# Layer-1 attention gate moved from TensorE row batches to VectorE dot pieces, with the modulation prefetch schedule re-timed

A Trainium2 kernel in raw Bass, reviewed for correctness before it was run.

## The reference

~~~python
import math
import jax, jax.numpy as jnp
from jax import lax
import numpy as np
D_MODEL = 1024
BATCH = 1
SEQ = 256
DEPTH = 2
N_MIXERS = 2
N_POOL_LAYERS = (DEPTH + 1) // 2
N_MOBA_LAYERS = DEPTH // 2
POOL_WINDOWS = (2, 4, 8, 16)
N_POOL_GROUPS = len(POOL_WINDOWS)
POOL_GROUP = D_MODEL // N_POOL_GROUPS
HEAD_DIM = 64
N_HEADS = D_MODEL // HEAD_DIM
MOBA_BLOCK = 256
MOBA_TOPK = 3
Q_CHUNK = 128
NUM_BUCKETS = 32
MAX_DISTANCE = 1024
D_FF = 4 * D_MODEL
EPS = 1e-6
def rmsnorm(x, g):
    xf = x.astype(jnp.float32)
    y = xf * lax.rsqrt(jnp.mean(xf * xf, axis=-1, keepdims=True) + EPS)
    return (y * g.astype(jnp.float32)).astype(x.dtype)
def modulate(h, shift, scale):
    return h * (1 + scale[:, None, :]) + shift[:, None, :]
def t5_bucket(dist):
    max_exact = NUM_BUCKETS // 2
    nf = jnp.maximum(dist, 1).astype(jnp.float32)
    large = max_exact + (jnp.log(nf / max_exact) / math.log(MAX_DISTANCE / max_exact)
                         * (NUM_BUCKETS - max_exact)).astype(jnp.int32)
    large = jnp.minimum(large, NUM_BUCKETS - 1)
    return jnp.where(dist < max_exact, dist, large)
def pool_mixer(h, w_pool, pool_scale):
    B, S, D = h.shape
    hf = h.astype(jnp.float32)
    cs = jnp.concatenate([jnp.zeros((B, 1, D), jnp.float32), jnp.cumsum(hf, axis=1)], axis=1)
    t = jnp.arange(S)
    groups = []
    for g, w in enumerate(POOL_WINDOWS):
        sl = slice(g * POOL_GROUP, (g + 1) * POOL_GROUP)
        cs_g = cs[:, :, sl]
        lo = jnp.maximum(t + 1 - w, 0)
        win_sum = cs_g[:, 1:] - jnp.take(cs_g, lo, axis=1)
        cnt = jnp.minimum(t + 1, w).astype(jnp.float32)[None, :, None]
        groups.append(win_sum / cnt - hf[:, :, sl])
    pooled = jnp.stack(groups, axis=2)
    y = jnp.einsum('bsgi,gio->bsgo', pooled, w_pool.astype(jnp.float32)).reshape(B, S, D)
    return (y * pool_scale.astype(jnp.float32)).astype(h.dtype)
def moba_attention(h, w_qkv, w_o, rel_bias):
    B, S, D = h.shape
    H, Dh, BL = N_HEADS, HEAD_DIM, MOBA_BLOCK
    qkv = h @ w_qkv
    q, k, v = jnp.split(qkv, 3, axis=-1)
    q = q.reshape(B, S, H, Dh).transpose(0, 2, 1, 3)
    k = k.reshape(B, S, H, Dh).transpose(0, 2, 1, 3)
    v = v.reshape(B, S, H, Dh).transpose(0, 2, 1, 3)
    nb = -(-S // BL)
    pad = nb * BL - S
    kb = jnp.pad(k, ((0, 0), (0, 0), (0, pad), (0, 0))).reshape(B, H, nb, BL, Dh)
    vb = jnp.pad(v, ((0, 0), (0, 0), (0, pad), (0, 0))).reshape(B, H, nb, BL, Dh)
    kmean = jnp.mean(kb.astype(jnp.float32), axis=3)
    top = min(MOBA_TOPK, nb - 1)
    scale = HEAD_DIM ** -0.5
    rb = rel_bias.astype(jnp.float32)
    rbT = rb.T
    bi = jnp.arange(B)[:, None, None]
    hi = jnp.arange(H)[None, :, None]
    hi4 = jnp.arange(H)[None, :, None, None]
    n_chunks = S // Q_CHUNK
    def chunk_fn(ci):
        s0 = ci * Q_CHUNK
        qf = lax.dynamic_slice_in_dim(q, s0, Q_CHUNK, axis=2).astype(jnp.float32)
        tq = s0 + jnp.arange(Q_CHUNK)
        own = s0 // BL
        k_own = lax.dynamic_index_in_dim(kb, own, axis=2, keepdims=False)
        v_own = lax.dynamic_index_in_dim(vb, own, axis=2, keepdims=False)
        dist_own = tq[:, None] - (own * BL + jnp.arange(BL))[None, :]
        bias_own = rb[t5_bucket(jnp.maximum(dist_own, 0))].transpose(2, 0, 1)[None]
        logit_own = jnp.einsum('bhqd,bhkd->bhqk', qf, k_own.astype(jnp.float32)) * scale + bias_own
        logit_own = jnp.where((dist_own >= 0)[None, None], logit_own, -jnp.inf)
        logits = []
        sel = []
        if top > 0:
            gate = jnp.einsum('bhqd,bhnd->bhqn', qf, kmean)
            past = jnp.arange(nb) < own
            gate = jnp.where(past[None, None, None], gate, -jnp.inf)
            _, idx = lax.top_k(gate, top)
            for r in range(top):
                idx_r = idx[..., r]
                k_sel = kb[bi, hi, idx_r]
                kpos = idx_r[..., None] * BL + jnp.arange(BL)
                dist = tq[None, None, :, None] - kpos
                bias_r = rbT[hi4, t5_bucket(jnp.maximum(dist, 0))]
                lg = jnp.einsum('bhqd,bhqkd->bhqk', qf, k_sel.astype(jnp.float32)) * scale + bias_r
                lg = jnp.where((idx_r < own)[..., None], lg, -jnp.inf)
                logits.append(lg)
                sel.append(idx_r)
        logits.append(logit_own)
        p = jax.nn.softmax(jnp.concatenate(logits, axis=-1), axis=-1)
        out = jnp.einsum('bhqk,bhkd->bhqd', p[..., top * BL:], v_own.astype(jnp.float32))
        for r in range(top):
            v_sel = vb[bi, hi, sel[r]]
            out = out + jnp.einsum('bhqk,bhqkd->bhqd', p[..., r * BL:(r + 1) * BL],
                                   v_sel.astype(jnp.float32))
        return out.astype(h.dtype)
    o = lax.map(chunk_fn, jnp.arange(n_chunks))
    o = o.transpose(1, 0, 3, 2, 4).reshape(B, S, D)
    return o @ w_o
def squared_relu_mlp(h, w_up, w_down):
    a = jax.nn.relu(h @ w_up)
    return (a * a) @ w_down
def first_inputs(seed: int = 0) -> dict:
    key = jax.random.key(seed)
    ks = jax.random.split(key, 16)
    f32 = jnp.float32
    D = D_MODEL
    nrm = lambda k, shape, s: jax.random.normal(k, shape, f32) * s
    return {
        "x": nrm(ks[0], (BATCH, SEQ, D), 1.0),
        "c": nrm(ks[1], (BATCH, D), 1.0),
        "rel_bias": nrm(ks[2], (NUM_BUCKETS, N_HEADS), 0.5),
        "w_mod": nrm(ks[3], (DEPTH, D, 6 * D), 0.5 * D ** -0.5),
        "b_mod": nrm(ks[4], (DEPTH, 6 * D), 0.02),
        "norm_mix": 1.0 + nrm(ks[5], (DEPTH, D), 0.02),
        "norm_mlp": 1.0 + nrm(ks[6], (DEPTH, D), 0.02),
        "w_pool": nrm(ks[7], (N_POOL_LAYERS, N_POOL_GROUPS, POOL_GROUP, POOL_GROUP), POOL_GROUP ** -0.5),
        "pool_scale": 1.0 + nrm(ks[8], (N_POOL_LAYERS, D), 0.05),
        "w_qkv": nrm(ks[9], (N_MOBA_LAYERS, D, 3 * D), D ** -0.5),
        "w_o": nrm(ks[10], (N_MOBA_LAYERS, D, D), D ** -0.5),
        "w_up": nrm(ks[11], (DEPTH, D, D_FF), D ** -0.5),
        "w_down": nrm(ks[12], (DEPTH, D_FF, D), D_FF ** -0.5),
        "norm_final": 1.0 + nrm(ks[13], (D,), 0.02),
    }
def first_block(x, c, rel_bias, w_mod, b_mod, norm_mix, norm_mlp, w_pool, pool_scale,
              w_qkv, w_o, w_up, w_down, norm_final):
    c_act = jax.nn.silu(c)
    for i in range(DEPTH):
        mod = c_act @ w_mod[i] + b_mod[i]
        sh1, sc1, g1, sh2, sc2, g2 = jnp.split(mod, 6, axis=-1)
        h = modulate(rmsnorm(x, norm_mix[i]), sh1, sc1)
        if i % N_MIXERS == 0:
            y = pool_mixer(h, w_pool[i // N_MIXERS], pool_scale[i // N_MIXERS])
        else:
            y = moba_attention(h, w_qkv[i // N_MIXERS], w_o[i // N_MIXERS], rel_bias)
        x = x + g1[:, None, :] * y
        h = modulate(rmsnorm(x, norm_mlp[i]), sh2, sc2)
        x = x + g2[:, None, :] * squared_relu_mlp(h, w_up[i], w_down[i])
    return rmsnorm(x, norm_final)
DEPTH_2 = 1
D_CONV = 1024
CONV_K = 31
D_RNN = 1280
LRU_HEADS = 16
LRU_BLOCK = D_RNN // LRU_HEADS
LRU_CONV_K = 4
LRU_C = 8.0
D_FF_2 = ((int(math.ceil(8 * D_MODEL / 3)) + 255) // 256) * 256
IN_SPLITS = (2 * D_CONV, D_RNN, D_RNN, D_MODEL, D_MODEL)
D_IN = sum(IN_SPLITS)
def rmsnorm_2(x, g):
    xf = x.astype(jnp.float32)
    y = xf * lax.rsqrt(jnp.mean(xf * xf, axis=-1, keepdims=True) + EPS)
    return (y * g.astype(jnp.float32)).astype(x.dtype)
def layernorm(x, g, b):
    xf = x.astype(jnp.float32)
    mu = jnp.mean(xf, axis=-1, keepdims=True)
    xc = xf - mu
    var = jnp.mean(xc * xc, axis=-1, keepdims=True)
    y = xc * lax.rsqrt(var + EPS) * g.astype(jnp.float32) + b.astype(jnp.float32)
    return y.astype(x.dtype)
def causal_depthwise_conv(u, w, b):
    k, c = w.shape
    u_pad = jnp.pad(u, ((0, 0), (k - 1, 0), (0, 0)))
    y = lax.conv_general_dilated(
        u_pad, w[:, None, :].astype(u.dtype), window_strides=(1,), padding='VALID',
        dimension_numbers=('NWC', 'WIO', 'NWC'), feature_group_count=c)
    return y + b.astype(u.dtype)
def _linear_recurrence_combine(left, right):
    a1, b1 = left
    a2, b2 = right
    return a1 * a2, a2 * b1 + b2
def rg_lru(xb, wa, ba, wx, bx, lam):
    bsz, s, d = xb.shape
    xf = xb.astype(jnp.float32)
    xh = xf.reshape(bsz, s, LRU_HEADS, LRU_BLOCK)
    r = jax.nn.sigmoid(jnp.einsum('bshi,hij->bshj', xh, wa.astype(jnp.float32)).reshape(bsz, s, d)
                       + ba.astype(jnp.float32))
    i = jax.nn.sigmoid(jnp.einsum('bshi,hij->bshj', xh, wx.astype(jnp.float32)).reshape(bsz, s, d)
                       + bx.astype(jnp.float32))
    log_a = -LRU_C * r * jax.nn.softplus(-lam.astype(jnp.float32))
    a = jnp.exp(log_a)
    mult = jnp.sqrt(-jnp.expm1(2.0 * log_a))
    bterm = mult * (i * xf)
    _, h = lax.associative_scan(_linear_recurrence_combine, (a, bterm), axis=1)
    return h.astype(xb.dtype)
def second_inputs(seed: int = 0) -> dict:
    key = jax.random.key(seed)
    ks = jax.random.split(key, 32)
    f32 = jnp.float32
    L = DEPTH_2
    def nrm(k, shape, fan_in, scale=1.0):
        return jax.random.normal(k, shape, f32) * (scale * fan_in ** -0.5)
    def small(k, shape, s=0.02):
        return jax.random.normal(k, shape, f32) * s
    x = jax.random.normal(ks[0], (BATCH, SEQ, D_MODEL), f32)
    a0 = jax.random.uniform(ks[16], (L, D_RNN), f32, 0.9, 0.999)
    lru_lambda = jnp.log(a0) - jnp.log1p(-a0)
    return {
        "x": x,
        "norm1_g": 1.0 + small(ks[1], (L, D_MODEL)),
        "w_in": nrm(ks[2], (L, D_MODEL, D_IN), D_MODEL),
        "b_in": small(ks[3], (L, D_IN)),
        "conv_dw_w": nrm(ks[4], (L, CONV_K, D_CONV), CONV_K),
        "conv_dw_b": small(ks[5], (L, D_CONV)),
        "conv_ln_g": 1.0 + small(ks[6], (L, D_CONV)),
        "conv_ln_b": small(ks[7], (L, D_CONV)),
        "conv_w_out": nrm(ks[8], (L, D_CONV, D_MODEL), D_CONV),
        "conv_b_out": small(ks[9], (L, D_MODEL)),
        "lru_conv_w": nrm(ks[10], (L, LRU_CONV_K, D_RNN), LRU_CONV_K),
        "lru_conv_b": small(ks[11], (L, D_RNN)),
        "lru_wa": nrm(ks[12], (L, LRU_HEADS, LRU_BLOCK, LRU_BLOCK), LRU_BLOCK),
        "lru_ba": small(ks[13], (L, D_RNN)),
        "lru_wx": nrm(ks[14], (L, LRU_HEADS, LRU_BLOCK, LRU_BLOCK), LRU_BLOCK),
        "lru_bx": small(ks[15], (L, D_RNN)),
        "lru_lambda": lru_lambda,
        "lru_w_out": nrm(ks[17], (L, D_RNN, D_MODEL), D_RNN),
        "w_mix_out": nrm(ks[18], (L, D_MODEL, D_MODEL), D_MODEL),
        "norm2_g": 1.0 + small(ks[19], (L, D_MODEL)),
        "ffn_w1": nrm(ks[20], (L, D_MODEL, D_FF_2), D_MODEL),
        "ffn_w3": nrm(ks[21], (L, D_MODEL, D_FF_2), D_MODEL),
        "ffn_w2": nrm(ks[22], (L, D_FF_2, D_MODEL), D_FF_2),
        "norm_f_g": 1.0 + small(ks[23], (D_MODEL,)),
    }
def second_block(x, norm1_g, w_in, b_in, conv_dw_w, conv_dw_b, conv_ln_g, conv_ln_b,
              conv_w_out, conv_b_out, lru_conv_w, lru_conv_b, lru_wa, lru_ba, lru_wx,
              lru_bx, lru_lambda, lru_w_out, w_mix_out, norm2_g, ffn_w1, ffn_w3, ffn_w2,
              norm_f_g):
    split_idx = list(np.cumsum(IN_SPLITS)[:-1])
    for l in range(DEPTH_2):
        h = rmsnorm_2(x, norm1_g[l])
        z = h @ w_in[l] + b_in[l]
        z_glu, z_rx, z_rg, z_ga, z_gb = jnp.split(z, split_idx, axis=-1)
        u = z_glu[..., :D_CONV] * jax.nn.sigmoid(z_glu[..., D_CONV:])
        u = causal_depthwise_conv(u, conv_dw_w[l], conv_dw_b[l])
        u = jax.nn.silu(layernorm(u, conv_ln_g[l], conv_ln_b[l]))
        y_a = u @ conv_w_out[l] + conv_b_out[l]
        xb = causal_depthwise_conv(z_rx, lru_conv_w[l], lru_conv_b[l])
        hb = rg_lru(xb, lru_wa[l], lru_ba[l], lru_wx[l], lru_bx[l], lru_lambda[l])
        y_b = (hb * jax.nn.gelu(z_rg, approximate=True)) @ lru_w_out[l]
        m = jax.nn.sigmoid(z_ga) * y_a + jax.nn.sigmoid(z_gb) * y_b
        x = x + m @ w_mix_out[l]
        h = rmsnorm_2(x, norm2_g[l])
        x = x + (jax.nn.silu(h @ ffn_w1[l]) * (h @ ffn_w3[l])) @ ffn_w2[l]
    return rmsnorm_2(x, norm_f_g)
def setup_inputs(seed=0):
    out = dict(first_inputs(seed))
    for name, value in second_inputs(seed + 1).items():
        if name != "x":
            out[name + "_2"] = value
    return out
def reference(
    x, c, rel_bias, w_mod, b_mod, norm_mix, norm_mlp, w_pool, pool_scale, w_qkv, w_o, w_up,
    w_down, norm_final, norm1_g_2, w_in_2, b_in_2, conv_dw_w_2, conv_dw_b_2, conv_ln_g_2,
    conv_ln_b_2, conv_w_out_2, conv_b_out_2, lru_conv_w_2, lru_conv_b_2, lru_wa_2, lru_ba_2,
    lru_wx_2, lru_bx_2, lru_lambda_2, lru_w_out_2, w_mix_out_2, norm2_g_2, ffn_w1_2, ffn_w3_2,
    ffn_w2_2, norm_f_g_2,
):
    x = first_block(
        x, c, rel_bias, w_mod, b_mod, norm_mix, norm_mlp, w_pool, pool_scale, w_qkv, w_o, w_up,
        w_down, norm_final,
    )
    return second_block(
        x, norm1_g_2, w_in_2, b_in_2, conv_dw_w_2, conv_dw_b_2, conv_ln_g_2, conv_ln_b_2,
        conv_w_out_2, conv_b_out_2, lru_conv_w_2, lru_conv_b_2, lru_wa_2, lru_ba_2, lru_wx_2,
        lru_bx_2, lru_lambda_2, lru_w_out_2, w_mix_out_2, norm2_g_2, ffn_w1_2, ffn_w3_2,
        ffn_w2_2, norm_f_g_2,
    )
_drawn_inputs = setup_inputs
def setup_inputs(seed=0):
    import zlib
    import numpy as np
    out = dict(_drawn_inputs(seed))
    spreads = {}
    factors = {'norm_mix': 7.384,
     'norm_mlp': 3.835,
     'pool_scale': 3.608,
     'norm1_g_2': 4.959,
     'b_in_2': 3.388,
     'conv_dw_b_2': 12.495,
     'conv_ln_g_2': 142.965,
     'conv_ln_b_2': 132.477,
     'conv_b_out_2': 92.867,
     'lru_conv_b_2': 12.586,
     'lru_ba_2': 55.546,
     'lru_bx_2': 46.045,
     'norm2_g_2': 17.816,
     'norm_f_g_2': 23.239}
    for name, (base, spread) in spreads.items():
        noise = np.random.default_rng([zlib.crc32(name.encode()), seed]).standard_normal(out[name].shape)
        drawn = base * np.exp(spread * noise) if base else spread * noise
        out[name] = __import__('jax').numpy.asarray(drawn.astype(out[name].dtype))
    for name, factor in factors.items():
        out[name] = (out[name] * factor).astype(out[name].dtype)
    return out
~~~

## The kernel before

This version passed the check below.

Parts that the change does not touch are left out, as marked.

~~~python
from contextlib import ExitStack, contextmanager
import math
import numpy as np
import concourse.bass as bass
from concourse import mybir
ALU = mybir.AluOpType
ACT = mybir.ActivationFunctionType
AX = mybir.AxisListType
F32 = mybir.dt.float32
F32R = mybir.dt.float32r
P = 128
SEQ = 256
D = 1024
DC = D // P
FFC = 4 * D // P
RC = 1280 // P
F2C = 2816 // P
HEADS, HD = 16, 64
EPS = 1e-6
WINDOWS = (2, 4, 8, 16)
TAPS, RTAPS = 31, 4
UT = 8
PAIR = 2 * UT * P
RAW = 4
HL = 4
LINE, HALF = 128, 16
ROW = 288
HI_LEAD = 4
LO_LEAD = 3
PHASES = [("pool", 2, 8), ("up0", 32, 32), ("down0", 32, 8), ("qkv", 24, 24), ("o", 8, 8),
          ("up1", 32, 32), ("down1", 32, 8), ("glu", 16, 16), ("rx", 10, 10), ("rg", 10, 10),
          ("gates", 8, 20), ("gb", 8, 8), ("ga", 8, 8), ("lru", 10, 8), ("conv", 8, 8),
          ("mix", 8, 8), ("ffn", 44, 44), ("w2", 22, 8)]
GLU_SPLIT = 8
WHOLE = ("rg", "gb", "ga", "lru")
ACT_READS = ("rg", "gates", "gb", "ga")
U0, B0, T0, A0, NATIVE = {}, {}, {}, {}, set()
def _phases():
    units = tiles = by_vector = by_scalar = turned = 0
    for name, u, t in PHASES:
        U0[name], B0[name], T0[name], A0[name] = units, tiles + turned, by_vector, by_scalar
        if name == "glu":
            B0[name], turned = tiles + 2, 2
            NATIVE.update(range(units + GLU_SPLIT, units + u))
        if name in WHOLE:
            NATIVE.update(range(units, units + u))
        units, tiles = units + u, tiles + t
        if name in ACT_READS:
# ... lines 49 to 52 left out
N_UNITS = _phases()
N_PAIRS = N_UNITS // 2
def slot_user(u):
    return max(n for n in range(u) if n not in NATIVE and n % HL == u % HL)
def splits(u):
    return u + 1 - sum(n <= u for n in NATIVE)
def count_of(name, i, j):
    if isinstance(i, int):
        return splits(U0[name] + 8 * i + j)
    return 8 * i + splits(U0[name] + j)
SC1, SH1, G1, SC2, SH2, G2 = range(6)
MOD_ORDER = (1, 0, 2, 4, 3, 5)
MODS = 48
MOD_FIRST = 20
def second_half(chunks):
    return [(m, k) for m in range(4, 8) for k in range(chunks)]
LRU_TILES, LAST_TILES = second_half(RC), second_half(F2C)
LRU_UNIT, LAST_UNIT = ({m: len(t) // UT + max(n for n, mk in enumerate(t) if mk[0] == m) // UT for m in range(4, 8)}
                       for t in (LRU_TILES, LAST_TILES))
W2_DONE = {11: (0, 1), 12: (2, 3)}
W2_DONE.update({min(LAST_UNIT[m] + 1, 21): (m,) for m in range(4, 8)})
VEC = {}
def _columns():
    at = 0
    for name, k in (("c", DC), ("b_mod", 96), ("norm_mix", 16), ("norm_mlp", 16), ("pool_scale", 8),
                    ("norm_final", 8), ("norm1", 8), ("norm2", 8), ("norm_f", 8), ("b_in", 52),
                    ("dw_w", TAPS * DC), ("dw_b", DC), ("ln_g", DC), ("ln_b", DC), ("cb", DC),
                    ("rw", RTAPS * RC), ("rb", RC), ("ba", RC), ("bx", RC), ("lam", RC)):
        VEC[name] = at
        at += k
    return at
NVEC = _columns()
def gate_tiles():
    return [sorted({r // P for h in range(m * P // 80, (m * P + P - 1) // 80 + 1)
                    for r in range(80 * h, 80 * h + 80)}) for m in range(RC)]
def gate_stream():
    out = []
    for m, ks in enumerate(gate_tiles()):
        for which in range(2):
            out += [(m, which, k, k == ks[0], k == ks[-1]) for k in ks]
    return out
GATES = gate_stream()
GATE_UNITS = 8
LAST_TAPS = (TAPS - 1) * DC
REC_AT = (1, 3, 5, 7, 9, 10, 11, 12, 13, 14)
MULT_AT = 3
HB_AT = (6, 7, 8, 9, 10, 11, 12, 13, 14, 15)
TAPS_AT = {"glu": [0, 0, 0, 0, 1, 1, 1, 1] + 5 * [7] + 3 * [4],
           "rx": 5 * [3, 0] + 5 * [4] + 2 * [8] + 3 * [5],
           "gates": 5 * [3] + 3 * [5],
           "gb": [1, 9, 9, 1, 9, 1, 7, 7] + 8 * [6]}
TAPS_AT["gb"][-1] = LAST_TAPS
GATE_AT = [(n * GATE_UNITS // len(GATES),
            n - sum(t * GATE_UNITS // len(GATES) < n * GATE_UNITS // len(GATES) for t in range(len(GATES))))
           for n in range(len(GATES))]
GATE_DONE = [GATE_AT[n][0] for n, g in enumerate(GATES) if g[4]]
ROWS = 4
SLOTS = 5
BATCHES = [((SC1, SH1, G1), g) for g in range(4)] + [((SC2, SH2), g) for g in range(4)]
HEAD = len(BATCHES)
BATCHES += [(48 + 8 * G1, None)]
ROW_COUNT = [ROWS if g is None else len(kinds) for kinds, g in BATCHES]
MOD_AT = {("up0", 28): HEAD}
COLS_AT = {("up0", 30): HEAD}
def rows_before(b):
    return sum(ROW_COUNT[:b])
def rows_of(b):
    kinds, g = BATCHES[b]
    return [(kinds, p) for p in range(ROWS)] if g is None else [(8 * kind, g) for kind in kinds]
DOTS = [(48 + 8 * kind, p) for kind in (SC2, SH2) for p in range(4)]\
    + [(base, p) for p in range(4) for base in (8 * G2, 48 + 8 * SC1, 48 + 8 * SH1)]\
    + [(48 + 8 * G2, p) for p in range(4)]
DOTS_AT = {("up0", 8 + (5 * d + 1) // 2): d for d in range(8)}
DOTS_AT.update({("down0", 8 * p + at): 8 + 3 * p + n for p in range(4) for n, at in enumerate((1, 2, 5))})
DOTS_AT.update({("down1", 8 * p): 20 + p for p in range(4)})
PIECES = [("rows", q) for q in range(MOD_FIRST)] + [("dots", d) for d in range(8)]\
    + [("rows", q) for q in range(MOD_FIRST, MOD_FIRST + ROWS)] + [("dots", d) for d in range(8, 24)]
ROWS_PIECE = [n for n, (kind, _) in enumerate(PIECES) if kind == "rows"]
DOTS_PIECE = [n for n, (kind, _) in enumerate(PIECES) if kind == "dots"]
PIECES_AFTER = [4, 5, 6, 7, 8, 10, 11, 12, 13, 14, 15, 16, 18, 19, 20, 22, 23, 24, 26, 27, 28, 30, 31, 32, 48, 49, 50, 51]
def pieces_after(p):
    return [MOD_FIRST + n for n, after in enumerate(PIECES_AFTER) if after == p]
def build(nc, weights, w_mod, w_dots, c_row, x_in, vectors, rel_bias, buckets, inv_count, identity, out):
    scratch = nc.dram_tensor("bias_by_distance", [HEADS, 384], F32, kind="Internal").ap()
    with ExitStack() as ctx:
        def sb(name, shape, dt=F32, where=ctx):
            return where.enter_context(nc.sbuf_tensor(name, shape, dt))
        def sem(name):
            return ctx.enter_context(nc.semaphore(name))
        def half_line(name, where=ctx):
            where.enter_context(nc.sbuf_tensor(f"{name}_half_line", [P, HALF], F32, align_bytes=LINE))
        raw = sb("raw", [P, RAW, PAIR])
        w_hi = ctx.enter_context(nc.sbuf_tensor("w_hi", [P, HL, UT * P], F32R, align_bytes=LINE))
        w_lo = sb("w_lo", [P, HL, UT * P], F32R)
        x = sb("x", [P, DC, SEQ])
        half_line("xg_lo")
        xg_lo = sb("xg_lo", [P, DC, ROW], F32R)
        with ExitStack() as part:
            half_line("xg_hi", part)
            xg_hi = sb("xg_hi", [P, DC, ROW], F32R, part)
        h32b = sb("h32b", [P, DC, ROW])
        sb("behind_h32b", [P, 2 * HALF])
        vec = sb("vec", [P, NVEC])
        modv = sb("modv", [P, 96])
        gain = sb("gain", [P, 4, DC])
        gate0 = sb("gate0", [P, DC])
        gain1 = sb("gain1", [P, DC])
        ones = sb("ones", [P, P])
        ident = sb("ident", [P, P])
        pick = sb("pick", [P, ROWS])
        rstd = sb("rstd", [P, SEQ + 2])
        rstd1 = sb("rstd1", [P, SEQ])
        var = sb("var", [P, SEQ])
        newt = sb("newt", [P, 2, SEQ])
        acc = sb("acc", [P, SEQ])
        acc2 = sb("acc2", [P, SEQ])
        sq = sb("sq", [P, 2, SEQ])
        ab = sb("ab", [P, 2, SEQ + 2])
        sp = sb("sp", [P, 8, RC])
        first = ExitStack()
        cz = sb("cz", [P, DC, 64], F32, first)
        mod_raw = sb("mod_raw", [P, SLOTS, DC * SEQ], F32, first)
        c_all = sb("c_all", [P, D], F32, first)
        mod_row = sb("mod_row", [P, 2, SEQ], F32, first)
        ub = sb("ub", [P, 2, SEQ], F32, first)
        sb2 = sb("sb2", [P, 2, SEQ], F32, first)
        with ExitStack() as part:
            PADW = SEQ + 16
            h_pad = sb("h_pad", [P, DC, PADW], F32, part)
            s2 = sb("s2", [P, DC, PADW], F32, part)
            s4 = sb("s4", [P, 6, PADW], F32, part)
            s8 = sb("s8", [P, 4, PADW], F32, part)
            s16 = sb("s16", [P, 2, PADW], F32, part)
            invc = sb("invc", [P, 4, 16], F32, part)
            rbx = sb("rbx", [33, HEADS], F32, part)
            bkt = sb("bkt", [33, 384], F32, part)
            bydist = sb("bydist", [HEADS, 384], F32, part)
            half_line("pool", part)
            pool_w_hi = sb("pool_w_hi", [P, 2, UT * P], F32R, part)
            pool_w_lo = sb("pool_w_lo", [P, 2, UT * P], F32R, part)
# ... lines 193 to 213 left out
        with ExitStack() as part:
            RXW = SEQ + RTAPS - 1
            UW = SEQ + TAPS - 1
# ... lines 217 to 237 left out
        four = [ctx.enter_context(nc.psum_tensor(f"bank{b}", [P, 512], F32)) for b in range(4)]
        s_banks = ctx.enter_context(nc.psum_tensor("s_banks", [P, 2, 512], F32))
        banks = four + [s_banks[:, e, :] for e in range(2)] + [ctx.enter_context(nc.psum_tensor(f"bank{b}", [P, 512], F32)) for b in (6, 7)]
# ... lines 241 to 317 left out
        def col(name, k, n=1):
            return vec[:, VEC[name] + k:VEC[name] + k + n]
        def loop_units(eng, name, step, end=None):
            n = PHASES[[p[0] for p in PHASES].index(name)][1] if end is None else end
            full = n // 8
            if full > 1:
# ... lines 324 to 331 left out
        def out_bank(name, v):
            if name in ("down0", "down1"):
                return banks[v % 2]
            if name == "qkv":
# ... lines 336 to 363 left out
        def _(sp):
            sp.dma_start(x[:], x_in).then_inc(x_in_s, 16)
            sp.dma_start(vec[:], vectors).then_inc(vec_in, 16)
            def piece(q):
                (kind, n), s = PIECES[q], q % SLOTS
                if q >= SLOTS:
                    before, m = PIECES[q - SLOTS]
                    if before == "rows":
                        sp.wait_ge(mod_rows, m + 1)
                    else:
                        sp.wait_ge(mod_dots, 2 * m + 2)
                src = w_mod if kind == "rows" else w_dots
                sp.dma_start(mod_raw[:, s, :], src[one(n)].rearrange("a p n -> p (a n)")).then_inc(mod_in[s], 16)
            def pair(p, s, base=0):
# ... lines 378 to 459 left out
        def _(pe):
# ... lines 461 to 477 left out
            def row(b, r):
                if r == 0 and b == 1:
                    pe.wait_ge(var_done, 1)
                elif r == 0 and b:
                    pe.wait_ge(mod_copied, b - 1 if b < HEAD else b)
                row_bank = row_banks[b % 2 if b < HEAD else 0]
                n = ROWS_PIECE[rows_before(b) + r]
                pe.wait_ge(mod_in[n % SLOTS], 16 * (n // SLOTS + 1))
# ... lines 486 to 490 left out
                mm.then_inc(mod_rows, 1)
            def rows(b):
                for r in range(ROW_COUNT[b]):
                    row(b, r)
            def cols(b):
# ... lines 496 to 498 left out
                for half in range(2):
                    mm = pe.matmul(col_bank[:, ROWS * half:ROWS * half + ROWS], mod_row[:, b % 2, half * P:(half + 1) * P],
                                   pick[:], start=True, stop=True)
                mm.then_inc(mod_cols, 1)
            def mod_work(name, v):
                if (name, v) in MOD_AT:
                    rows(MOD_AT[name, v])
                if (name, v) in COLS_AT:
                    cols(COLS_AT[name, v])
            def stats(ready, src, at=0, dst=stat_bank):
                pe.wait_ge(*ready)
# ... lines 510 to 543 left out
            cols(0)
            rows(1)
            cols(1)
            row(2, 0)
# ... lines 548 to 578 left out
            def bank_free(name, i, j):
                if name == "qkv":
                    pe.wait_ge(tile_read, T0[name] + 8 * i + j - 2)
                elif name == "up0" and i == 0 and j in (4, 5, 6):
                    pe.wait_ge(*((mod_read, HEAD), (tile_read, T0["up0"]), (mod_copied, HEAD))[j - 4])
                elif name in ("rx", "conv", "mix") or name == "glu" and 8 * i + j >= 4:
                    pe.wait_ge(*freed(name, 8 * i + j))
# ... lines 586 to 615 left out
            def down(name, i, j):
                high_ready(name, i, j)
                base = 0 if name == "down0" else 32
                dst = out_bank(name, j // 4)
                if j % 4 == 0:
# ... lines 621 to 630 left out
                mm.then_inc(pe_units, 1)
                if name == "down0":
                    mod_work(name, 8 * i + j)
            def first_down(name):
                for v in range(32 if name == "down0" else 8):
                    down(name, v // 8, v % 8)
                if name == "down1":
                    with pe.Fori(1, 4) as i:
                        for j in range(8):
# ... lines 640 to 659 left out
            up_phase("up0")
            first_down("down0")
            def scores(a):
                pe.wait_ge(qkv_done, 3 * a + 2)
                if a:
                    pe.wait_ge(logit_done, a)
                else:
                    pe.wait_ge(mod_read, len(BATCHES))
                heads = [slice(64 * e, 64 * e + 64) for e in range(2)]
                for e, r in enumerate(heads):
                    pe.matmul(s_banks[:, e, 0:128], qT[r, a % 2, 0:128], kT[r, a % 2, 0:128], start=True, stop=True)
                for e, r in enumerate(heads):
                    mm = pe.matmul(s_banks[:, e, 128:384], qT[r, a % 2, 128:256], kT[r, a % 2, :], start=True, stop=True)
                mm.then_inc(score_done, 1)
# ... lines 674 to 742 left out
            up_phase("up1")
            first_down("down1")
            def native(name, v, src):
                at = U0[name] + v
# ... lines 747 to 767 left out
            g = 0
            for n, (m, which, k, start, stop) in enumerate(GATES):
                w, s = GATE_AT[n]
                if s == 0:
# ... lines 772 to 809 left out
                    k, m = 2 * r + s // 4, 4 * h + s % 4
                    mm = by_low(out_bank(name, m)[:, 0:SEQ], (U0[name] + v) % HL, s, r_hi[:, k, :], k == 2 * per - 1)
                mm.then_inc(pe_units, 1)
            for v in range(10):
                lru(v)
                if v == 2:
                    stats((stat_in, 2), acc2)
                if v == 5:
                    stats((stat_in, 3), acc2)
            first_two("conv", xg_hi, xg_lo, SEQ, (ln_lo, 0))
            for j in range(2, 8):
                whole("conv", 0, j, xg_hi, xg_lo, SEQ)
            first_two("mix", act_hi, act_lo, SEQ, (act_lo_done, RC))
            for j in range(2, 8):
                whole("mix", 0, j, act_hi, act_lo, SEQ)
            first_two("ffn", xg_hi, xg_lo, SEQ, (xg_lo_done, 32))
            stats((acc_done, 44), acc)
            for j in range(2, 8):
                whole("ffn", 0, j, xg_hi, xg_lo, SEQ)
            with pe.Fori(1, 5) as i:
                for j in range(8):
                    whole("ffn", i, j, xg_hi, xg_lo, SEQ)
            for j in range(4):
                whole("ffn", 5, j, xg_hi, xg_lo, SEQ)
            for v in range(11):
                halves("w2", v, 11, f_hi, f_lo, (f_lo_done, 0))
            for v in range(11, 22):
                high_ready("w2", 0, v)
                for s in range(UT):
                    m, k = LAST_TILES[UT * (v - 11) + s]
                    by_high(banks[m][:, 0:SEQ], (U0["w2"] + v) % HL, s, f_hi[:, k, :], f_lo[:, k, :], k == 0)
                low_ready("w2", 0, v)
                for s in range(UT):
                    m, k = LAST_TILES[UT * (v - 11) + s]
                    mm = by_low(banks[m][:, 0:SEQ], (U0["w2"] + v) % HL, s, f_hi[:, k, :], k == F2C - 1)
                mm.then_inc(pe_units, 1)
            stats((acc_done, 53), acc, dst=banks[0])
        @block.scalar
        def _(act):
            def split(name, i, j):
                at = U0[name] + j + HI_LEAD
                if isinstance(i, int) and (8 * i + at >= N_UNITS or 8 * i + at in NATIVE):
                    return
                slot = (at // 2) % RAW
                act.wait_ge(landed[slot], 16 * i + 16 * (at // 8 + 1))
                if not isinstance(i, int):
                    act.wait_ge(pe_units, 8 * i + at - HL + 1)
                elif 8 * i + at >= U0["up0"] + HL:
                    act.wait_ge(pe_units, slot_user(8 * i + at) + 1)
                act.activation(pool_w_hi[:, at, :] if name == "pool" and at < 2 else w_hi[:, at % HL, :], raw[:, slot, (at % 2) * UT * P:(at % 2 + 1) * UT * P],
                               ACT.Copy).then_inc(hi_done, 1)
            def mod_copy(b):
                act.wait_ge(mod_rows, rows_before(b + 1))
                if b >= 2:
                    act.wait_ge(mod_cols, b - 1)
                row_bank = row_banks[b % 2 if b < HEAD else 0]
                act.activation(mod_row[:, b % 2, :], row_bank[:, 0:SEQ], ACT.Copy).then_inc(mod_copied, 1)
            def mod_work(name, v):
                if (name, v) in MOD_AT:
                    mod_copy(MOD_AT[name, v])
                if (name, v) == ("up0", 6):
                    act.wait_ge(c_row_in, 16)
                    act.activation(c_all[:], c_all[:], ACT.Silu).then_inc(c_row_act, 1)
            def root(n):
                act.wait_ge(var_done, n)
                act.activation(newt[:, 1, :], var[:], ACT.Abs_reciprocal_sqrt).then_inc(root_done, 1)
            act.wait_ge(x_in_s, 16)
            act.activation(h_pad[:, :, 16:], x[:], ACT.Square).then_inc(x_sq, 1)
            act.wait_ge(vec_in, 16)
            act.wait_ge(consts, 1)
            act.activation(cz[:, :, 31:32], vec[:, VEC["c"]:VEC["c"] + DC].rearrange("p (c a) -> p c a", a=1),
                           ACT.Silu).then_inc(c_act, 1)
            act.activation(sp[:, 0, :], col("lam", 0, RC), ACT.Abs).then_inc(c_act, 1)
            act.wait_ge(c_act, 2)
            act.activation(sp[:, 1, :], sp[:, 0, :], ACT.Exp, scale=-1.0).then_inc(c_act, 1)
            root(1)
            def modulated(g, b):
                act.wait_ge(xr_done, g + 1)
                act.wait_ge(gain_done, b + 1)
                for m in (2 * g, 2 * g + 1):
                    act.activation(h_pad[:, m, 16:], h_pad[:, m, 16:], ACT.Identity, bias=modv[:, 8 * SH1 + m:8 * SH1 + m + 1],
                                   scale=gain[:, 0, m:m + 1]).then_inc(h_done, 1)
            def high_square(g, b):
                act.wait_ge(gain_done, b + 1)
                for m in (2 * g, 2 * g + 1):
                    act.wait_ge(tile_read, m + 1)
                    act.activation(xg_hi[:, m, 0:SEQ], x[:, m, :], ACT.Copy, scale=gain[:, 1, m:m + 1]).then_inc(xg_hi_done, 1)
                for m in (2 * g, 2 * g + 1):
                    if m >= 2:
                        act.wait_ge(acc_done, m - 1)
                    act.activation(sq[:, m % 2, :], x[:, m, :], ACT.Square).then_inc(sq_done, 1)
            mod_copy(0)
            modulated(0, 0)
            mod_copy(1)
            modulated(1, 1)
            for v in (-4, -3):
                split("pool", 0, v)
            mod_copy(2)
            modulated(2, 2)
            mod_copy(3)
            modulated(3, 3)
            mod_copy(4)
            high_square(0, 4)
            for v in (-2, -1):
                split("pool", 0, v)
            mod_copy(5)
            high_square(1, 5)
            for v in (0, 1):
                split("pool", 0, v)
            mod_copy(6)
            high_square(2, 6)
            mod_copy(7)
            high_square(3, 7)
            split("pool", 0, 2)
            def res_square(name, n, i, j, gains, m_end=None):
                m = 2 * i + j
                act.wait_ge(tile_read, 2 * i + (T0[name] + j + 1))
                if name == "down0":
                    act.wait_ge(gain_done, HEAD + 1 + m // 2)
                if gains is not None:
                    act.activation(chunk(xg_hi, m), chunk(x, m), ACT.Copy, scale=gains(m)).then_inc(xg_hi_done, 1)
                if name == "down1":
                    act.activation(sq[:, 0, :], chunk(x, m), ACT.Square)
                    act.activation(sq[:, 1, :], chunk(x, m), ACT.Square, scale=col_at("norm_final", m)).then_inc(sq_done, 1)
# ... lines 934 to 966 left out
            def down(name, i, j, n, gains):
                if j % 4 == 3:
                    res_square(name, n, i, j // 4, gains)
                if name == "down0":
                    mod_work(name, 8 * i + j)
                split(name, i, j)
            up_phase("up0", 2)
            for v in range(32):
                down("down0", v // 8, v % 8, 1, gain_at(2))
            def exps(a):
                act.wait_ge(neg_done, a + 1)
# ... lines 978 to 1019 left out
            o_high(DC - 1)
            act.wait_ge(gain_done, HEAD + 5)
            for j in range(8):
                res_square("o", 2, 0, j, gain_at(3))
                split("o", 0, j)
            up_phase("up1", 4)
            loop_units(act, "down1", lambda i, j: down("down1", i, j, 3, lambda m: gain1[:, one(m)]))
            def activate(name, n, k, dst, func, b):
                act.wait_ge(tile_read, T0[name] + n + 1)
# ... lines 1029 to 1146 left out
            for v in range(22):
                for m in W2_DONE.get(v, ()):
                    res_square("w2", 5, 0, m, None)
                split("w2", v // 8, v % 8)
            root(9)
        @block.vector
        def _(ve):
# ... lines 1154 to 1180 left out
            def mod_group(b):
                kinds, g = BATCHES[b]
                n = ROW_COUNT[b]
                def of(t, at=0):
                    if g is None:
                        return t[:, at + kinds:at + kinds + 8].rearrange("p (r h) -> p r h", h=2)
                    return t[:, at:at + 48].rearrange("p (t c) -> p t c", c=8)[:, kinds[0]:kinds[0] + n, 2 * g:2 * g + 2]
# ... lines 1188 to 1191 left out
            def mod_work(name, v):
                if (name, v) in COLS_AT:
                    mod_group(COLS_AT[name, v])
                if (name, v) in DOTS_AT:
                    dots(DOTS_AT[name, v])
            def dots(d):
                (base, p), n = DOTS[d], DOTS_PIECE[d]
                if d == 0:
                    ve.wait_ge(c_row_act, 1)
# ... lines 1201 to 1207 left out
                if base == 48 + 8 * SC1:
                    ve.scalar_tensor_tensor(gain[:, 2, 2 * p:2 * p + 2], modv[:, at:at + 2], 1.0, col("norm_mix", 8 + 2 * p, 2), ALU.add,
                                            ALU.mult).then_inc(gain_done, 1)
                    ve.wait_ge(gain_done, HEAD + 1 + p)
            def make_gain(n, sc, norm_col):
                ve.scalar_tensor_tensor(gain[:, n, :], modv[:, sc:sc + DC], 1.0, norm_col, ALU.add, ALU.mult).then_inc(gain_done, 1)
# ... lines 1214 to 1218 left out
            def softplus():
                ve.wait_ge(c_act, 3)
                link(ve.tensor_scalar(sp[:, 2, :], sp[:, 1, :], 2.0, None, ALU.add))
                link(ve.reciprocal(sp[:, 3, :], sp[:, 2, :]))
                link(ve.tensor_tensor(sp[:, 2, :], sp[:, 1, :], sp[:, 3, :], ALU.mult))
                link(ve.tensor_tensor(sp[:, 3, :], sp[:, 2, :], sp[:, 2, :], ALU.mult))
                link(ve.tensor_scalar(sp[:, 4, :], sp[:, 3, :], 1.0 / 17, 1.0 / 15, ALU.mult, ALU.add))
                for k in (13, 11, 9, 7, 5, 3, 1):
                    link(ve.tensor_tensor(sp[:, 4, :], sp[:, 4, :], sp[:, 3, :], ALU.mult))
                    link(ve.tensor_scalar(sp[:, 4, :], sp[:, 4, :], 1.0 / k, None, ALU.add))
                link(ve.scalar_tensor_tensor(sp[:, 5, :], sp[:, 4, :], 2.0, sp[:, 2, :], ALU.mult, ALU.mult))
                link(ve.tensor_scalar(sp[:, 4, :], col("lam", 0, RC), -1.0, 0.0, ALU.mult, ALU.max))
                link(ve.tensor_tensor(sp[:, 5, :], sp[:, 5, :], sp[:, 4, :], ALU.add))
                link(ve.tensor_scalar(sp[:, 6, :], sp[:, 5, :], -8.0, None, ALU.mult))
                link(ve.tensor_scalar(sp[:, 7, :], sp[:, 5, :], 8.0, None, ALU.mult))
            ve.wait_ge(x_sq, 1)
            ve.tensor_reduce(acc[:], over_chunks(h_pad[:, :, 16:]), AX.X, ALU.add).then_inc(stat_in, 1)
# ... lines 1236 to 1242 left out
            def pool_gain(g, b):
                mod_group(b)
                c = slice(2 * g, 2 * g + 2)
                ve.scalar_tensor_tensor(gain[:, 0, c], modv[:, 8 * SC1 + 2 * g:8 * SC1 + 2 * g + 2], 1.0, col("norm_mix", 2 * g, 2), ALU.add,
                                        ALU.mult).then_inc(gain_done, 1)
                link(ve.tensor_tensor(gate0[:, c], modv[:, 8 * G1 + 2 * g:8 * G1 + 2 * g + 2], col("pool_scale", 2 * g, 2), ALU.mult))
            W, EDGE = slice(16, 16 + SEQ), slice(16, 32)
            def pool_means(g):
# ... lines 1251 to 1254 left out
                src = h
                for n, t in enumerate(sums):
                    step = 1 << n
                    link(ve.tensor_tensor(t[:, :, W], src[:, :, W], src[:, :, 16 - step:16 - step + SEQ], ALU.add))
# ... lines 1259 to 1270 left out
            def operand(g, b):
                mod_group(b)
                c = slice(2 * g, 2 * g + 2)
                ve.scalar_tensor_tensor(gain[:, 1, c], modv[:, 8 * SC2 + 2 * g:8 * SC2 + 2 * g + 2], 1.0, col("norm_mlp", 2 * g, 2), ALU.add,
                                        ALU.mult).then_inc(gain_done, 1)
                shift(8 * SH2, 2 * g, 2)
                ve.wait_ge(gain_done, b + 1)
                for m in (2 * g, 2 * g + 1):
# ... lines 1279 to 1289 left out
            ve.wait_ge(small_in, 48)
            ve.tensor_reduce(pick[:], ident[:].rearrange("p (c r) -> p r c", c=4)[:, 0:ROWS, :], AX.X, ALU.add).then_inc(pick_done, 1)
            pool_gain(0, 0)
            normed(1)
# ... lines 1294 to 1372 left out
            def residual(name, i, j, gate):
                m = 2 * i + j
                dst, src = chunk(x, m), out_bank(name, j)[:, 0:SEQ]
                if gate is None:
                    ve.tensor_tensor(dst, src, dst, ALU.add).then_inc(tile_read, 1)
                else:
                    g = modv[:, gate + m:gate + m + 1] if isinstance(m, int) else modv[:, bass.ds(m + gate, 1)]
                    ve.scalar_tensor_tensor(dst, src, g, dst, ALU.mult, ALU.add).then_inc(tile_read, 1)
            def finish(name, n, i, j, gains):
                m = 2 * i + j
                if gains is not None:
                    ve.wait_ge(xg_hi_done, 2 * i + (8 * n + j + 1))
                    src = xg_hi[:, one(m), 0:SEQ].rearrange("p a n -> p (a n)")
# ... lines 1386 to 1389 left out
                ve.wait_ge(acc_done, 2 * i + (9 * n + j))
                if name == "down1":
                    ve.wait_ge(acc2_done, 2 * i + (j + 1))
                    ve.tensor_tensor(acc2[:], acc2[:], sq[:, 1, :], ALU.add).then_inc(acc2_done, 1)
                ve.tensor_tensor(acc[:], acc[:], sq[:, 0 if name == "down1" else j % 2, :], ALU.add).then_inc(acc_done, 1)
            def down(name, n, i, j, gate, gains):
                mod_work(name, 8 * i + j)
                if name == "down1" and 8 * i + j == 2:
                    softplus()
                if j % 4 < 3:
# ... lines 1400 to 1407 left out
            for v in range(32):
                if v == 30:
                    shift(48 + 8 * SH1)
                down("down0", 1, v // 8, v % 8, 8 * G2, lambda m: gain[:, 2, one(m)])
            def logits(a):
                ve.wait_ge(toep_in[a % 2], 32 * (a // 2 + 1))
# ... lines 1414 to 1419 left out
                ve.wait_ge(max_done, a + 1)
                ve.tensor_scalar(smx[:, :, 2:4], smx[:, :, 0:2], -1.0, None, ALU.mult).then_inc(neg_done, 1)
            def normalize(a):
                ve.wait_ge(exp_done, 2 * a + 2)
                link(ve.reciprocal(smx[:, :, 6:8], smx[:, :, 4:6]))
                for e in range(2):
                    ve.tensor_scalar(probn[:, e, 0:128], prob[:, e, 0:128], smx[:, e, 6:7], None, ALU.mult)
                    mul = ve.tensor_scalar(probn[:, e, 128:384], prob[:, e, 128:384], smx[:, e, 7:8], None, ALU.mult)
                mul.then_inc(prob_done, 1)
            def values(a):
# ... lines 1430 to 1459 left out
            o_low(DC - 1)
            make_gain(3, 48 + 8 * SC2, col("norm_mlp", 8, DC))
            ve.wait_ge(gain_done, HEAD + 5)
            shift(48 + 8 * SH2)
            clear(2)
            for j in range(8):
                ve.wait_ge(pe_units, U0["o"] + j + 1)
                residual("o", 0, j, 48 + 8 * G1)
                split("o", 0, j)
                if j:
# ... lines 1470 to 1473 left out
            for v in range(32):
                down("down1", 3, v // 8, v % 8, 48 + 8 * G2, lambda m: gain1[:, one(m)])
            def scaled(name, v, w=SEQ):
                ve.wait_ge(pe_units, U0[name] + v + 1)
# ... lines 1478 to 1505 left out
            for v in range(16):
                m = v // 2
                if v == 0:
                    ve.wait_ge(stat_mm, 6)
                    link(ve.tensor_scalar(acc2[:], stat_bank[:, 0:SEQ], 1.0 / D, EPS, ALU.mult, ALU.add))
                    link(ve.tensor_scalar(newt[:, 1, :], acc2[:], EPS, None, ALU.mult))
                    ve.scalar_tensor_tensor(var[:], stat_bank[:, SEQ:2 * SEQ], 1.0 / D, newt[:, 1, :], ALU.mult, ALU.add)\
                        .then_inc(var_done, 1)
# ... lines 1514 to 1588 left out
            ve.wait_ge(stat_mm, 7)
            link(ve.tensor_scalar(newt[:, 0, :], stat_bank[:, 0:SEQ], 1.0 / D, None, ALU.mult))
            ve.tensor_tensor(y[:], y[:], newt[:, 0:1, :].broadcast_to((P, DC, SEQ)), ALU.subtract).then_inc(ln_c, 1)
            final_gain(4, 8)
# ... lines 1593 to 1626 left out
            for m in range(8):
                ve.wait_ge(pe_units, U0["mix"] + m + 1)
                residual("mix", 0, m, None)
                split("mix", 0, m)
                if m:
# ... lines 1632 to 1656 left out
            for v in range(22):
                split("w2", v // 8, v % 8)
                for m in W2_DONE.get(v, ()):
                    ve.wait_ge(pe_units, U0["w2"] + (11 if m < 4 else LAST_UNIT[m] + 1))
                    residual("w2", 0, m, None)
                    finish("w2", 5, 0, m, None)
            norm(10, 9, rstd[:, 0:SEQ], banks[0])
            for m in range(DC):
                ve.scalar_tensor_tensor(yout[:, m, :], x[:, m, :], col("norm_f", m), rstd[:, 0:SEQ], ALU.mult, ALU.mult)\
                    .then_inc(yout_done, 1)
def bucket_table():
# ... lines 1668 to 1678 left out
    return t
def columns(a, chunks=None):
    return np.ascontiguousarray(a.reshape(-1, P).T)
def tiles_of(w):
    k, m = w.shape
    return w.reshape(k // P, P, m // P, P).transpose(0, 2, 1, 3)
def stream(inputs):
    units = []
    def unit(tiles):
        block = np.zeros((P, UT, P), np.float32)
        for s, t in enumerate(tiles):
            block[:, s, :] = t
        units.append(block.reshape(P, UT * P))
    def by_output(w, order=None):
        t = tiles_of(w)
        for m in (range(t.shape[1]) if order is None else order):
            for k in range(0, t.shape[0], UT):
                unit([t[k + s, m] for s in range(UT)])
# ... lines 1697 to 1723 left out
    for v in range(GATE_UNITS):
        unit([full[g[1]][g[2], g[0]] for n, g in enumerate(GATES) if GATE_AT[n][0] == v])
    for name in ("gb", "ga"):
        by_output(inputs["w_in_2"][0], order[name])
# ... lines 1728 to 1739 left out
def layouts(inputs):
# ... lines 1741 to 1744 left out
    def features(base, p):
        at = P * (base % 48 + 2 * p)
        return w_mod[base // 48, :, :, at:at + 2 * P]
    by_rows = [features(base, p).transpose(1, 0, 2).reshape(P, DC * SEQ) for b in range(len(BATCHES)) for base, p in rows_of(b)]
    by_dots = [features(base, p).reshape(D, 2, P).transpose(2, 1, 0).reshape(P, 2 * D) for base, p in DOTS]
    parts = [("c", inputs["c"]), ("b_mod", b_mod), ("norm_mix", inputs["norm_mix"]), ("norm_mlp", inputs["norm_mlp"]),
             ("pool_scale", inputs["pool_scale"]), ("norm_final", inputs["norm_final"]), ("norm1", inputs["norm1_g_2"]),
             ("norm2", inputs["norm2_g_2"]), ("norm_f", inputs["norm_f_g_2"]), ("b_in", None),
             ("dw_w", inputs["conv_dw_w_2"]), ("dw_b", inputs["conv_dw_b_2"]), ("ln_g", inputs["conv_ln_g_2"]),
             ("ln_b", inputs["conv_ln_b_2"]), ("cb", inputs["conv_b_out_2"]), ("rw", inputs["lru_conv_w_2"]),
             ("rb", inputs["lru_conv_b_2"]), ("ba", inputs["lru_ba_2"]), ("bx", inputs["lru_bx_2"]),
             ("lam", inputs["lru_lambda_2"])]
    assert [p[0] for p in parts] == list(VEC)
    vectors = np.concatenate([b_in[:, order] if a is None else columns(np.asarray(a)) for _, a in parts], axis=1)
    assert vectors.shape == (P, NVEC)
    return {
# ... lines 1761 to 1767 left out
        "buckets": bucket_table(),
        "inv_count": (1.0 / np.minimum(np.arange(1, SEQ + 1)[None, :], np.array(WINDOWS)[:, None])).astype(np.float32),
        "identity": np.eye(P, dtype=np.float32),
    }
def kernel(**inputs):
# ... lines 1773 to 1777 left out
    args = [nc.dram_tensor(k, a.shape, mybir.dt.from_np(a.dtype), kind="ExternalInput").ap() for k, a in arrays.items()]
    out = nc.dram_tensor("y_out", (D, SEQ), F32, kind="ExternalOutput").ap()
    build(nc, *args, out)
    got = run_bass_kernel_spmd(nc, [arrays], core_ids=[0]).results[0]["y_out"]
    return np.ascontiguousarray(np.asarray(got).T)[None]
~~~

## The change

The gate `48 + 8 * G1` used to be computed in the middle of `up0` by a ninth row batch: four TensorE row passes, a ScalarE copy, a column turn and a VectorE read. The change drops that batch and computes the gate as four more VectorE dot pieces, so TensorE runs `up0` without interruption. The twelve early dots are spread over `up0` at every second unit from 7 to 29, and the SiLU of the broadcast conditioning row moves one unit earlier. The DMA slots for pieces 20 to 47 keep their number, with seven of them issued after other weight pairs.

~~~diff
--- before.py
+++ after.py
@@ -109,28 +109,25 @@
 ROWS = 4
 SLOTS = 5
 BATCHES = [((SC1, SH1, G1), g) for g in range(4)] + [((SC2, SH2), g) for g in range(4)]
 HEAD = len(BATCHES)
-BATCHES += [(48 + 8 * G1, None)]
 ROW_COUNT = [ROWS if g is None else len(kinds) for kinds, g in BATCHES]
-MOD_AT = {("up0", 28): HEAD}
-COLS_AT = {("up0", 30): HEAD}
+MOD_AT, COLS_AT = {}, {}
 def rows_before(b):
     return sum(ROW_COUNT[:b])
 def rows_of(b):
     kinds, g = BATCHES[b]
     return [(kinds, p) for p in range(ROWS)] if g is None else [(8 * kind, g) for kind in kinds]
-DOTS = [(48 + 8 * kind, p) for kind in (SC2, SH2) for p in range(4)]\
+DOTS = [(48 + 8 * kind, p) for kind in (SC2, SH2, G1) for p in range(4)]\
     + [(base, p) for p in range(4) for base in (8 * G2, 48 + 8 * SC1, 48 + 8 * SH1)]\
     + [(48 + 8 * G2, p) for p in range(4)]
-DOTS_AT = {("up0", 8 + (5 * d + 1) // 2): d for d in range(8)}
-DOTS_AT.update({("down0", 8 * p + at): 8 + 3 * p + n for p in range(4) for n, at in enumerate((1, 2, 5))})
-DOTS_AT.update({("down1", 8 * p): 20 + p for p in range(4)})
-PIECES = [("rows", q) for q in range(MOD_FIRST)] + [("dots", d) for d in range(8)]\
-    + [("rows", q) for q in range(MOD_FIRST, MOD_FIRST + ROWS)] + [("dots", d) for d in range(8, 24)]
+DOTS_AT = {("up0", 7 + 2 * d): d for d in range(12)}
+DOTS_AT.update({("down0", 8 * p + at): 12 + 3 * p + n for p in range(4) for n, at in enumerate((1, 2, 5))})
+DOTS_AT.update({("down1", 8 * p): 24 + p for p in range(4)})
+PIECES = [("rows", q) for q in range(MOD_FIRST)] + [("dots", d) for d in range(28)]
 ROWS_PIECE = [n for n, (kind, _) in enumerate(PIECES) if kind == "rows"]
 DOTS_PIECE = [n for n, (kind, _) in enumerate(PIECES) if kind == "dots"]
-PIECES_AFTER = [4, 5, 6, 7, 8, 10, 11, 12, 13, 14, 15, 16, 18, 19, 20, 22, 23, 24, 26, 27, 28, 30, 31, 32, 48, 49, 50, 51]
+PIECES_AFTER = [4, 5, 6, 7, 8, 9, 10, 11, 12, 13, 14, 15, 18, 19, 20, 22, 23, 24, 26, 27, 28, 30, 31, 32, 48, 49, 50, 51]
 def pieces_after(p):
     return [MOD_FIRST + n for n, after in enumerate(PIECES_AFTER) if after == p]
 def build(nc, weights, w_mod, w_dots, c_row, x_in, vectors, rel_bias, buckets, inv_count, identity, out):
     scratch = nc.dram_tensor("bias_by_distance", [HEADS, 384], F32, kind="Internal").ap()
@@ -866,9 +863,9 @@
                 act.activation(mod_row[:, b % 2, :], row_bank[:, 0:SEQ], ACT.Copy).then_inc(mod_copied, 1)
             def mod_work(name, v):
                 if (name, v) in MOD_AT:
                     mod_copy(MOD_AT[name, v])
-                if (name, v) == ("up0", 6):
+                if (name, v) == ("up0", 5):
                     act.wait_ge(c_row_in, 16)
                     act.activation(c_all[:], c_all[:], ACT.Silu).then_inc(c_row_act, 1)
             def root(n):
                 act.wait_ge(var_done, n)
~~~

## The check

The check is the build for the chip, then a run in the instruction-level simulator with its race detector on. The run must end, and the outputs must be finite and agree with the reference within bounds. The ways it can end:

A. it passes
B. a data race: two accesses to the same memory (SBUF, PSUM or DRAM) that nothing orders, a PSUM bank conflict among them
C. a semaphore race: a wait that different increments can meet, or an increment or clear that is not ordered with a wait and can change what the wait sees
D. deadlock or hang: instructions wait on each other for ever, whether the build finds the cycle, the simulator stops, or the run times out
E. NaN or inf turns up in an output or on the way
F. wrong values: finite, but they differ from the reference by more than the check allows
G. a read of memory that was never written or still holds another tile's data, or an access out of bounds
H. the build refuses the kernel: no space, an operand or instruction that the hardware rules do not allow, or a check of the builder such as low-precision accumulation
I. the chip stops the program with an error

## The review, before the run

**Piece bookkeeping.** Before: 20 rows, 8 dots, 4 rows, 16 dots, which is 48 pieces. Now: 20 rows and 28 dots, still 48. `PIECES_AFTER` still has 28 entries, for pieces 20 to 47. `DOTS` has 12 + 12 + 4 = 28 entries. `DOTS_AT` covers 0–11 in `up0`, 12–23 in `down0` and 24–27 in `down1`, each once and in VectorE program order. The wait `mod_dots, 2 * m + 2` therefore still names the right dot. `layouts` builds `by_rows` and `by_dots` from the same tables, so the DRAM shapes follow (20 and 28 entries). A slot holds `DC*SEQ` = 2048 floats, equal to `2 * D`.

**Deadlock through the sync queue (first risk).** Piece 20+n is issued after pair `PIECES_AFTER[n]` and waits for piece 15+n.
- n = 0..4 wait on rows 15..19, all in the head batches.
- n = 5..11 are issued after pair n+4 and wait for dot n−5, at `up0` unit 2n−3, stream unit 2n−1. With the split leads of 3 and 4, reaching it needs stream units up to about 2n+3, so pair n+1. That is three pairs to spare.
- n = 12 follows pair 18 and needs dot 7 (unit 21, about pair 13). n = 16 follows pair 23 and needs dot 11 (unit 29, about pair 17).
- n = 17 follows pair 24 and needs dot 12 at `down0` 1 (about pair 20). n = 23 follows pair 32 and needs dot 18 at `down0` 17 (about pair 28).

**The other direction.** VectorE stops at unit 7+2d until piece 20+d lands. For d ≤ 11 that piece follows pair d+4, whose raw slot needs pair d split, stream units up to 2d+1. VectorE has already split to about 2d+11. No cycle.

**Slot reuse.** `mod_raw` slot q % 5 is refilled only after its previous reader signals. `mod_in[s]` never has two DMAs in flight, so its counts cannot be met early.

**Conditioning row.** ScalarE activates `c_all` at `("up0", 5)` after `c_row_in`. Dot 0 at unit 7 waits on `c_row_act`. ScalarE unit 5 needs nothing from VectorE beyond unit 7.

**gain_done.** `HEAD` was 8 before the old append and is still 8. Increments are 4 from `pool_gain`, 4 from `operand`, 4 from dots with base `48 + 8 * SC1`, and 1 from `make_gain(3, ...)`. `HEAD + 1 + p` and `HEAD + 5` stay exact. The new base, 64, does not match the `SC1` test (48).

**PSUM.** `mod_read` and `mod_copied` now end at 8. `bank_free` asks for `HEAD` = 8, and `scores` asks for `len(BATCHES)` = 8, so neither hangs. The weaker `scores` wait guarded the ninth batch's banks, which are no longer written. Earlier `up0` reads of those banks precede the operands that `down0` consumes, and `qkv_done` comes later still. With `MOD_AT` and `COLS_AT` empty, TensorE, ScalarE and VectorE all drop the ninth batch together.

**Gate values.** `residual("o", ...)` reads `modv` columns 64..71. Dots 8..11 write them at units 23 to 29, a whole phase earlier. The dot path already serves `8 * G2`, read by VectorE soon afterwards, and `48 + 8 * SC1`, read at once, so its result must already be ordered on the same engine. `features(64, p)` takes the same weight columns as the removed rows, so the values change only by fp32 rounding. All 96 `modv` columns are still written.

**Least trust.** The VectorE `up0` driver is not shown. It must call `mod_work` at unit 7, while the earliest dot used to sit at unit 8; ScalarE must likewise reach unit 5. Both need Python-unrolled early units. ScalarE was already served at unit 6, and dots fell on odd and even units up to 26, so a plain loop over 32 units is by far the likeliest form. The scratch operand of `dots` is also unseen, but the same code ran one unit later before.

Chances: A 0.89, B 0.03, C 0.01, D 0.03, E 0.005, F 0.02, G 0.005, H 0.01, I 0.00.

Forecast: A.

## The result

The version passed the check. It also gave the right result on a Trainium2 chip.

## An earlier try

An earlier version of this change deadlocked:

~~~text
DeadlockException: Deadlock detected!
simulate(): machine quiescent with 36 timeline(s) still parked — deadlock:
  core 0 I-10404: parked on SemWait { wait: SyncWait { sync_type: semaphore, id: 156, ant_name: Some("score_done"), wait_mode: sem_ge_imm, wait_value: Some(1), wait_reg: None }, receive_overhead_ns: 7 }
  core 0 I-10406: parked on DeviceAcquire { device: Engine { engine: DVE, component: WAIT_STAGE }, role: OTHER, parts: DeviceParts { mask: 65535, mode: 0 } }
  core 0 I-10407: parked on DeviceAcquire { device: Engine { engine: DVE, component: WAIT_STAGE }, role: OTHER, parts: DeviceParts { mask: 65535, mode: 0 } }
  core 0 I-10409: parked on DeviceAcquire { device: Engine { engine: DVE, component: WAIT_STAGE }, role: OTHER, parts: DeviceParts { mask: 65535, mode: 0 } }
  core 0 I-10411: parked on DeviceAcquire { device: Engine { engine: DVE, component: WAIT_STAGE }, role: OTHER, parts: DeviceParts { mask: 65535, mode: 0 } }
  core 0 I-12557: parked on DeviceAcquire { device: Engine { engine: Pool, component: WAIT_STAGE }, role: OTHER, parts: DeviceParts { mask: 65535, mode: 0 } }
[cut]
~~~

From that version to this one:

~~~diff
--- before.py
+++ after.py
@@ -104,19 +104,18 @@
 TAPS_AT["gb"][-1] = LAST_TAPS
 GATE_AT = [(n * GATE_UNITS // len(GATES),
             n - sum(t * GATE_UNITS // len(GATES) < n * GATE_UNITS // len(GATES) for t in range(len(GATES))))
            for n in range(len(GATES))]
 GATE_DONE = [GATE_AT[n][0] for n, g in enumerate(GATES) if g[4]]
 ROWS = 4
 SLOTS = 5
 BATCHES = [((SC1, SH1, G1), g) for g in range(4)] + [((SC2, SH2), g) for g in range(4)]
 HEAD = len(BATCHES)
-BATCHES += [(48 + 8 * G1, None)]
 ROW_COUNT = [ROWS if g is None else len(kinds) for kinds, g in BATCHES]
 MOD_AT, COLS_AT = {}, {}
 def rows_before(b):
     return sum(ROW_COUNT[:b])
 def rows_of(b):
     kinds, g = BATCHES[b]
     return [(kinds, p) for p in range(ROWS)] if g is None else [(8 * kind, g) for kind in kinds]
 DOTS = [(48 + 8 * kind, p) for kind in (SC2, SH2, G1) for p in range(4)]\
     + [(base, p) for p in range(4) for base in (8 * G2, 48 + 8 * SC1, 48 + 8 * SH1)]\
~~~

## Which parts matter

Each of these was run through the same check:

- the change without its part at lines 113 to 116 (from `BATCHES += [(48 + 8 * G1, None)]`) of the kernel before: was refused by the build ("IndexError: list index out of range /   line 648, in step: mod_work(name, 8 * i + j) /   line 504, in mod_work: rows(MOD_AT[name, v])")
- the change without its part at lines 122 to 132 (from `DOTS = [(48 + 8 * kind, p) for kind in (SC2, SH2) for p in range(4)]\`) of the kernel before: was refused by the build ("IndexError: slice (Some(20), Some(21), None) for dimension 0 is out of range [0, 20] for [20, 128, 2048] /   line 361, in build: @block.sync /   line 409, in _: pair_and_pieces(p)")
- the change without its part at lines 870 to 870 (from `if (name, v) == ("up0", 6):`) of the kernel before: passed the check

## Why

**The scores wait.** The earlier try decides this one.

On TensorE, `scores` comes after `first_down("down0")`. Its first trip does `pe.wait_ge(mod_read, len(BATCHES))`, and only after that wait does it reach `mm.then_inc(score_done, 1)`. On VectorE, `logits` is defined after the `down0` loop.

The earlier try had emptied `MOD_AT` and `COLS_AT` but kept `BATCHES += [(48 + 8 * G1, None)]`, so the wait asked for 9. VectorE calls `mod_group` once per head batch (four `pool_gain`, four `operand`), and its ninth call came through `COLS_AT`. That leaves 8, read as one `mod_read` increment per call; the increment itself is on a left-out line.

The tool shows instruction I-10404 waiting for `score_done` to reach 1. The holder is TensorE, earlier in the dataflow, waiting for an increment that no longer exists. No TensorE line is among those printed, so this link is inferred. The only difference from that try to this version is the removed line, and it makes `len(BATCHES)` 8.

**Tables that must move together.** `rows_before(8)` is 4·3 + 4·2 = 20.
- With the ninth batch and `MOD_AT` restored against the new `PIECES`, `ROWS_PIECE` has 20 entries and index 20 is asked for. The build said "IndexError: list index out of range" at `rows(MOD_AT[name, v])`.
- With the old `PIECES` against eight batches, a row piece 20 is sliced from a tensor of 20. The build said "slice (Some(20), Some(21), None) for dimension 0 is out of range [0, 20] for [20, 128, 2048]".

These two halves guard each other at build time. The stale wait had no such guard, and only the simulation found it.

**Piece schedule.** Dot d is piece 20 + d and follows pair `PIECES_AFTER[d]`. Its slot waits for piece 15 + d through `sp.wait_ge(mod_dots, 2 * m + 2)` when that piece is a dot.
- Piece 27 (dot 7) is issued after pair 11 and waits for dot 2 at `up0` unit 11, stream unit 13. A split lead of 4 reaches stream unit 17, pair 8, so pair 11 is not needed first.
- The last four pieces follow pairs 48 to 51 and wait for dots 19 to 22, the latest at `down0` unit 26, stream unit 60, about pair 32.

The earlier try already had this table and reached the score stage, so it supports the `up0` and `down0` part of the schedule. The passing run covers the rest. Putting a dot so late that the sync queue waits for a unit whose weights sit behind that wait would hang (not run).

**Conditioning row.** Dot 0 is now at unit 7 and does `ve.wait_ge(c_row_act, 1)`. The run with the SiLU left at `("up0", 6)` passed, so moving it to 5 is not needed for correctness.

**Counts that stayed.** `HEAD` is computed before the old append, so `HEAD + 1 + p` and `HEAD + 5` keep their values. The test `base == 48 + 8 * SC1` is 48 and the gate's base is 64, so the new dots add nothing to `gain_done`. Giving the gate a base that met that test would release those waits early (not run).

**Gate columns.** Dots 8 to 11, at units 23 to 29, write the columns that `residual("o", 0, j, 48 + 8 * G1)` reads, on the same engine and three phases later. The wait inside `dots` that follows the write is on left-out lines; the race detector raised nothing.

**Not settled.** The margins of the schedule, the body of `dots`, and whether the change saves any time are not shown.

## On a chip

The version also gave the right result on a Trainium2 chip, so the pass is backed by a chip run; how often it ran there, and how long it took, is not shown. The Trainium skill's page "VectorE: DVE Perf Modes" says the pipeline drain does not make a same-engine read-after-write safe, and the lines inside `dots` that would show its ordering are left out.

## The review in hindsight

The review was right. The step that decided it is "`scores` asks for `len(BATCHES)` = 8, so neither hangs", together with the remark that all three engines drop the ninth batch together. That is exactly the place where the earlier try hung with 9 against 8.

It gave least trust to the unseen `up0` driver, and dealt with the wait derived from a table's length in the PSUM paragraph. The pass shows that the driver does serve those units. The run with the SiLU left at unit 6 passed too, so the move to unit 5 was not needed for the pass.

The piece count also stopped at n = 23. Pieces 44 to 47, after pairs 48 to 51, were left uncounted, though their margin is wide (dot 22 is reached at about pair 32).

## What to carry to other kernels

When a batch of work is removed, search every wait whose value comes from the length of its table and recount the increments that remain. Here the empty schedule tables with the batch still listed built cleanly and hung only at a much later stage. Index and shape mismatches between the tables were caught by the build, while a stale semaphore value was found only by simulating. A deadlock that parks one engine should be traced back to the producer's own waits, since the missing increment may belong to work that no longer exists.
